# A change to a kernel

A Trainium2 kernel in raw Bass. Each change is traced through the code before it is run; then its result is given, and at the end why.

## The inputs

From the reference program:

~~~python
D_MODEL = 2048
BATCH = 1
SEQ = 256
DEPTH = 1
SSM_WIDTH = D_MODEL // 2
SSM_GROUP = 16
SSM_GROUPS = SSM_WIDTH // SSM_GROUP
SSM_STATE = 64
ATTN_WIDTH = D_MODEL - SSM_WIDTH
HEAD_DIM = 128
N_HEADS = ATTN_WIDTH // HEAD_DIM
DILATED_BRANCHES = ((128, 1), (512, 4), (2048, 16))
FFN_HIDDEN = ((8 * D_MODEL + 3 * 256 - 1) // (3 * 256)) * 256
IN_PROJ_WIDTH = SSM_WIDTH + 3 * ATTN_WIDTH
N_MOD = 6
DT_MIN = 1e-3
DT_MAX = 1e-1
NORM_EPS = 1e-6
MASK_VALUE = -1e30
CHUNK = 64
N_META = 16
D_MIX = D_MODEL
D_POOL = D_MIX // 2
POOL_WINDOWS = (2, 4, 8, 16)
N_POOL_GROUPS = len(POOL_WINDOWS)
POOL_GROUP = D_POOL // N_POOL_GROUPS
D_ATT = D_MIX - D_POOL
N_HEADS_2 = D_ATT // HEAD_DIM
D_IN = D_POOL + 3 * D_ATT + N_HEADS_2
D_FF = ((8 * D_MODEL // 3 + 255) // 256) * 256
Q_BLOCK = 128
EPS = 1e-6
_drawn_inputs = setup_inputs
def setup_inputs(seed=0):
    out = dict(first_inputs(seed))
    for name, value in second_inputs(seed + 1).items():
        if name != "x":
            out[name + "_2"] = value
    return out
def setup_inputs(seed=0):
    import zlib
    import numpy as np
    out = dict(_drawn_inputs(seed))
    spreads = {}
    factors = {'norm1_w': 8.0,
     'ssm_a_re': 64.0,
     'ssm_a_im': 64.0,
     'ssm_log_dt': 64.0,
     'ssm_b_re': 64.0,
     'ssm_b_im': 64.0,
     'ssm_c_re': 64.0,
     'ssm_c_im': 64.0,
     'q_norm_w': 8.0,
     'k_norm_w': 8.0,
     'norm2_w': 8.0,
     'ffn1_norm_2': 11.368,
     'q_norm_2': 128.667,
     'k_norm_2': 101.287,
     'ffn2_norm_2': 10.932,
     'mix_norm_2': 4.001,
     'b_forget_2': 33.024,
     'pool_scale_2': 8.0}
    for name, (base, spread) in spreads.items():
        noise = np.random.default_rng([zlib.crc32(name.encode()), seed]).standard_normal(out[name].shape)
        drawn = base * np.exp(spread * noise) if base else spread * noise
        out[name] = __import__('jax').numpy.asarray(drawn.astype(out[name].dtype))
    for name, factor in factors.items():
        out[name] = (out[name] * factor).astype(out[name].dtype)
    return out
~~~

## The kernel

This version passes the check below. Parts that the changes do not touch are left out, as marked.

~~~python
from contextlib import ExitStack
import numpy as np
import concourse.bass as bass
from concourse import mybir
F32 = mybir.dt.float32
F32R = mybir.dt.float32r
ALU = mybir.AluOpType
ACT = mybir.ActivationFunctionType
AX_X = mybir.AxisListType.X
P = 128
D = 2048
KT = D // P
QUADS = KT // 4
SEQ = 256
META = 16
T = META + SEQ
# ... lines 17 to 19 left out
GROUP = 512
CK = 4
RING = 4
PARTS = (4, 4, 3)
STATES = 64
SSM_TILES = 64 * STATES // P
STEP = 4
STEPS = SEQ // STEP
P_PHI, P_DEC, P_ZRE, P_ZIM, P_ARE, P_AIM, P_ROWS = 0, 1, 2, 3, 4, 8, 12
# ... lines 29 to 36 left out
V_C, V_N1, V_N2, V_F1, V_MIX, V_F2, V_D, V_PS, V_QK = 0, 16, 32, 48, 64, 80, 96, 104, 112
V_ROWS = 116
SHIFT1, SCALE1, GATE1, SHIFT2, SCALE2, GATE2 = 0, 16, 32, 48, 64, 80
C_IDENT, C_ONES, C_ONEHOT, C_END = 0, 128, 256, 256 + HEADS * HEADS
def constants():
    ident = np.eye(P, dtype=np.float32)
# ... lines 43 to 48 left out
    dist, mult, mask = [], [], []
# ... lines 50 to 71 left out
        self.before = {k: tally[k] for k in "SV"}
# ... lines 73 to 86 left out
    def add(name, iters, groups, cpg, order=None):
# ... lines 88 to 105 left out
def build(nc, a, out):
    phases = plan()
    byname = {p.name: p for p in phases}
    order = {p.name: i for i, p in enumerate(phases)}
    stack = ExitStack()
    with stack:
# ... lines 112 to 122 left out
        raw = [at(f"raw{i}", [P, CK, GROUP]) for i in range(RING)]
# ... lines 124 to 126 left out
        res = at("res", [P, KT, T])
# ... lines 128 to 134 left out
        sig = at("sig", [P, 4, T])
        val = at("val", [P, 4, T])
# ... lines 137 to 143 left out
        vecs = at("vecs", [P, V_ROWS])
# ... lines 145 to 151 left out
        ident = const[:, C_IDENT:C_IDENT + P]
        ones = const[:, C_ONES:C_ONES + P]
# ... lines 154 to 160 left out
        acc1 = at("acc1", [P, 8, GROUP], offset=proj_at)
# ... lines 162 to 166 left out
        def over(which, name, shape, dt=F32):
            n = (4 * int(np.prod(shape[1:])) + 63) // 64 * 64
            o = area[which][0]
            area[which][0] += n
            assert area[which][0] <= area[which][1], name
            return at(name, shape, dt, offset=o)
        bb = over("x", "bb", [P, 2, SSM_TILES, 16])
        ctr = over("x", "ctr", [P, 2, SSM_TILES, 16])
        steps = over("x", "steps", [P, STEPS])
        parb = over("x", "parb", [P, 6, SSM_TILES])
        par_at = cursor[0]
        par = at("par", [P, P_ROWS, SSM_TILES])
        wf = at("wf", [P, KT, HEADS], offset=par_at)
        wf_hi = at("wf_hi", [P, KT, HEADS], F32R, offset=par_at + 4 * KT * HEADS)
        wf_lo = at("wf_lo", [P, KT, HEADS], F32R, offset=par_at + 8 * KT * HEADS)
        eb = over("h", "eb", [P, 2, 2, 4, 128])
        cp = over("h", "cp", [P, 2, 4, 160])
        bt = over("h", "bt", [P, 2, 4, 128])
        pm = over("h", "pm", [P, 4, 256])
        tt = over("h", "tt", [P, 4, 128])
        hh = over("h", "hh", [P, 2, 4, STEPS])
        gg = over("q", "gg", [P, 2, 4, STEPS])
        t1 = over("q", "t1", [P, 2, 4, STEPS])
        t2 = over("q", "t2", [P, 2, 4, STEPS])
        cs = over("s", "cs", [P, 4, STEPS])
        sn = over("s", "sn", [P, 4, STEPS])
        fr = over("s", "fr", [P, 4, STEPS])
        kk = over("s", "kk", [P, 4, STEPS])
        ab = over("s", "ab", [P, 4, STEPS])
        dec = over("s", "dec", [P, 4, STEPS])
        pe_ = over("s", "pe_", [P, 2, 192])
        dd = over("s", "dd", [P, P])
        b_nat = over("t", "b_nat", [P, 2, SSM_TILES, 16])
        b_tmp = over("t", "b_tmp", [P, 2, SSM_TILES, 16])
        pre = over("t", "pre", [32, 19, P])
# ... lines 202 to 207 stand in the diff
        vt_at = area["m"][0]
        vt = over("m", "vt", [P, 3, HEADS, P])
        vt2 = at("vt2", [P, 3, 4, P], offset=vt_at)
        win2 = at("win2", [P, 2, 2, T], offset=vt_at + 4 * 3 * 4 * P)
        lg = over("m", "lg", [P, 2, T])
        ex = over("m", "ex", [P, 2, T])
        pn = over("m", "pn", [P, 2, T])
        pt = over("m", "pt", [P, 2, 3 * P])
        area["m"][0] += 256
        rq = at("rq", [HEADS, 5, T], offset=ssq_at)
        rq2 = at("rq2", [HEADS, 4, T], offset=ssq_at)
# ... lines 219 to 221 left out
        st = over("m", "st", [P, 2, 4])
        pw_at = area["m"][0]
        pw = over("m", "pw", [P, 4, 2, 256])
# ... lines 225 to 227 left out
        mult = at("mult", [P, 384], offset=ssq_at)
# ... lines 229 to 231 left out
        causal = over("m", "causal", [P, 416])
        fg_at = area["m"][0]
        fg = over("m", "fg", [HEADS, 4, T])
        fg_r = at("fg_r", [HEADS, 4, T], F32R, offset=fg_at)
        bf = over("m", "bf", [HEADS, 1])
        cq = over("m", "cq", [P, 2, HEADS])
        sq = at("sq", [P, 2, T])
        ps = stack.enter_context(nc.psum_tensor("ps", [P, 8, 512], F32))
        def sem(name):
            return stack.enter_context(nc.semaphore(name))
        raw_landed = [sem(f"raw_landed{i}") for i in range(RING)]
        hi_ready, lo_ready = sem("hi_ready"), sem("lo_ready")
        chunk_done = sem("chunk_done")
        bank_free = [sem("bank_free_a"), sem("bank_free_b")]
        sig_ready, glu_mul, hid_step, hid_ready = sem("sig_ready"), sem("glu_mul"), sem("hid_step"), sem("hid_ready")
        gate_mul, next_hi_ready = sem("gate_mul"), sem("next_hi_ready")
        act_ready = sem("act_ready")
        sq_ready, ssq_ready, ssq_sum = sem("sq_ready"), sem("ssq_ready"), sem("ssq_sum")
        ms_ready, root_ready, norm_val, norm_bias = sem("ms_ready"), sem("root_ready"), sem("norm_val"), sem("norm_bias")
        dve_link, act_link, pool_link = sem("dve_link"), sem("act_link"), sem("pool_link")
# ... lines 252 to 257 stand in the diff
        fr_step, fr_ready, tab_step, tab_ready, dec_ready, dd_ready = (sem(n) for n in (
            "fr_step", "fr_ready", "tab_step", "tab_ready", "dec_ready", "dd_ready"))
        rot_step, g_ready, h_ready, y_ready = (sem(n) for n in ("rot_step", "g_ready", "h_ready", "y_ready"))
        hs_sq, hs_mm, hs_ms, hs_root, hs_rstd, hs_bc, hs_done = (sem(n) for n in (
            "hs_sq", "hs_mm", "hs_ms", "hs_root", "hs_rstd", "hs_bc", "hs_done"))
        hs_read, sel_in, kf_t, kf_copied, bias_in, v_half = (sem(n) for n in ("hs_read", "sel_in", "kf_t", "kf_copied", "bias_in", "v_half"))
        v_t, v_copied = sem("v_t"), sem("v_copied")
        score, logit, negmax, expd, wgt, p_norm, p_t, p_copied, pv, pv_hi, pv_free = (sem(n) for n in (
            "score", "logit", "negmax", "expd", "wgt", "p_norm", "p_t", "p_copied", "pv", "pv_hi", "pv_free"))
        pre_act, pre_pool, par_ready, inverse = sem("pre_act"), sem("pre_pool"), sem("par_ready"), sem("inverse")
        gelu_done, y_split, pool_zero = sem("gelu_done"), sem("y_split"), sem("pool_zero")
        wf_split, wf_in = sem("wf_split"), sem("wf_in")
        norm_tile, res_tile, sq_tile, sum_tile = (sem(n) for n in ("norm_tile", "res_tile", "sq_tile", "sum_tile"))
        tile_done, tile_free = sem("tile_done"), sem("tile_free")
        heads_squared, heads_summed, heads_read, heads_root, heads_rstd, heads_spread, heads_normed = (sem(n) for n in (
            "heads_squared", "heads_summed", "heads_read", "heads_root", "heads_rstd", "heads_spread", "heads_normed"))
        sel_turned = sem("sel_turned")
        fg_mm, fg_step, cq_t, cq_ready = sem("fg_mm"), sem("fg_step"), sem("cq_t"), sem("cq_ready")
        pooled, pmm, pm_val, pm_hi, pm_free = sem("pooled"), sem("pmm"), sem("pm_val"), sem("pm_hi"), sem("pm_free")
        out_t, out_copied, out_done = sem("out_t"), sem("out_copied"), sem("out_done")
# ... lines 278 to 280 left out
        def w_ada(c, col):
            return ada_rows[:, CK * c:CK * c + CK, bass.ds(col, GROUP)]
# ... lines 283 to 309 left out
        def loop(eng, start, end, body):
            if end - start == 1:
                body(start)
            elif end > start:
                with eng.Fori(start, end) as i:
                    body(i)
# ... lines 316 to 318 left out
        def stream(sp, name, head=True, rest=True):
# ... lines 320 to 323 left out
            def body(it, first=False):
                for j in range(p.body):
                    if first and not (head if j < RING else rest):
                        continue
                    if j >= RING:
                        sp.wait_ge(*used(p, it, j - RING))
                    elif not first:
                        sp.wait_ge(*used(p, it - 1, p.body - RING + j))
                    elif prev is not None:
                        sp.wait_ge(*used(prev, prev.iters - 1, prev.body - RING + j))
# ... lines 334 to 339 left out
                    sp.dma_start(raw[j % RING][:, :, :], src_).then_inc(raw_landed[j % RING], 16)
# ... lines 341 to 343 left out
        def landed(eng, p, it, j):
            eng.wait_ge(raw_landed[j % RING], 16 * (p.n0 // RING + j // RING + 1) + it * (16 * p.body // RING))
        def split_hi(act, p, it, j):
# ... lines 347 to 351 left out
            act.activation(w_hi[b][:, :, :], raw[j % RING][:, :, :], ACT.Copy).then_inc(hi_ready, 1)
# ... lines 353 to 357 left out
        def condition(dve, p, it, j, acc, c):
            landed(dve, p, it, j)
            v = p.nth(it, j)
            for t in range(CK):
                w, x = raw[j % RING][:, t, :], cond[:, CK * c + t:CK * c + t + 1]
                if not (isinstance(v, int) and v == 0 and t == 0):
                    dve.wait_ge(acc_step, CK * v + t)
                if c == 0 and t == 0:
                    dve.tensor_scalar(acc, w, x, None, ALU.mult).then_inc(acc_step, 1)
                else:
                    dve.scalar_tensor_tensor(out=acc, in0=w, scalar=x, in1=acc, op0=ALU.mult, op1=ALU.add).then_inc(acc_step, 1)
        def gather(pe, acc, bank_, col):
            for m in range(4):
                mm = pe.matmul(ps[:, bank_, col + m:col + m + 1], acc[:, P * m:P * m + P], ones[:, 0:1], start=True, stop=True,
                               skip_group_check=True)
            mm.then_inc(mod_sum, 1)
        def acc_of(buf, it):
            return buf[:, it, :] if isinstance(it, int) else buf[:, bass.ds(it, 1), :].rearrange("p a n -> p (a n)")
# ... lines 376 to 435 left out
        def products(pe, name, hi, lo, cols, ready, norm=None, beside=None, within=None):
# ... lines 437 to 439 left out
            def body(it, norm=None, within=None):
                for j in range(p.per["S"]):
# ... lines 442 to 447 left out
                    if norm and j == 4:
                        pe.wait_ge(ms_ready, NORMS.index(norm) + 1)
# ... lines 450 to 477 left out
        def norm_pe(pe, name, bank_=0):
            i = NORMS.index(name)
            for g in range(QUADS):
                pe.wait_ge(ssq_ready, QUADS * i + g + 1)
                mm = pe.matmul(ps[:, bank_, 0:T], ones, ssq[:, g, :], start=(g == 0), stop=(g == QUADS - 1))
            mm.then_inc(ssq_sum, 1)
        def root_act(act, name):
            act.wait_ge(ms_ready, NORMS.index(name) + 1)
            act.activation(rstd[:, :], rtmp[:, :], ACT.Sqrt).then_inc(root_ready, 1)
        def norm_act(act, name, shift=None):
# ... lines 488 to 491 left out
            for k in range(KT):
                act.wait_ge(norm_val, KT * n + k + 1)
                act.activation(act_hi[:, k, :], (val, sig)[k // 4 % 2][:, k % 4, :], ACT.Identity, bias=mod[:, shift + k:shift + k + 1]).then_inc(norm_bias, 1)
        def mean_dve(dve, name, bank_=0):
            i = NORMS.index(name)
            dve.wait_ge(ssq_sum, i + 1)
            dve.tensor_scalar(rtmp[:, :], ps[:, bank_, 0:T], 1.0 / D, EPS, ALU.mult, ALU.add).then_inc(ms_ready, 1)
        def root_dve(dve, name):
            i = NORMS.index(name)
            dve.wait_ge(root_ready, i + 1)
            link(dve, "dve", dve.reciprocal(rstd[:, :], rstd[:, :]))
        def norm_dve(dve, name, weight, w0, shift, second):
# ... lines 504 to 507 left out
            for q in range(QUADS):
# ... lines 509 to 515 left out
                for t in range(4):
                    k = 4 * q + t
                    dve.wait_ge(norm_val, KT * n + k + 1)
                    dve.wait_ge(norm_bias, KT * n + k + 1)
# ... lines 520 to 529 left out
        def squares_act(act, q, count, n):
            act.activation(sig[:, :, :], res[:, 4 * q:4 * q + 4, :] if isinstance(q, int) else
                           res[:, bass.ds(4 * q, 4), :], ACT.Square).then_inc(sq_ready, 1)
        def squares_dve(dve, q, count):
            dve.wait_ge(sq_ready, count + 1)
            o = ssq[:, q, :] if isinstance(q, int) else ssq[:, bass.ds(q, 1), :].rearrange("p a n -> p (a n)")
            dve.tensor_reduce(o, sig[:, :, :].rearrange("p t n -> p n t"), AX_X, ALU.add).then_inc(ssq_ready, 1)
# ... lines 537 to 546 left out
        def next_lo(dve, name, q):
            dve.wait_ge(next_hi_ready, QUADS * list(LATER).index(name) + q + 1)
# ... lines 549 to 575 left out
        def copy_out(act, p, it, g):
# ... lines 577 to 591 left out
            act.activation(proj[:, k:k + 4, cols], src, ACT.Copy).then_inc(bank_free[g % 2], 1)
# ... lines 593 to 598 left out
        def gate_act(act, p, it, g):
            if g == 0:
                cols = ffn_cols(p.name)
                q = hid0(p) + it
                if deferred(p):
                    act.wait_ge(bank_free[0], group_index(p, it, 0) + 1)
                    n = cols.stop - cols.start
                    act.activation(sig[:, :, 0:n], sig[:, :, 0:n], ACT.Silu).then_inc(sig_ready, 1)
# ... lines 607 to 609 left out
                act.activation(sig[:, :, 0:cols.stop - cols.start], bank(0, cols), ACT.Silu).then_inc(bank_free[0], 1)
        def deferred(p):
            return not p.name.startswith("ffn1")
        def gate_dve(dve, p, it, g):
# ... lines 614 to 616 left out
            if g == 0 and deferred(p):
                group_done(dve, p, it, 0)
                dve.wait_ge(hid_ready, q)
                dve.tensor_tensor(sig[:, :, 0:n], bank(0, cols), per_token(cols), ALU.mult).then_inc(bank_free[0], 1)
            if g == 1:
# ... lines 622 to 624 left out
                if deferred(p):
                    dve.tensor_tensor(val[:, :, 0:n], bank(1, cols), per_token(cols), ALU.mult).then_inc(bank_free[1], 1)
                    dve.wait_ge(bank_free[1], group_index(p, it, 1) + 1)
                    dve.wait_ge(sig_ready, q - sum(PARTS) + 1)
                    dve.tensor_tensor(val[:, :, 0:n], sig[:, :, 0:n], val[:, :, 0:n], ALU.mult).then_inc(gate_mul, 1)
                    dve.wait_ge(gate_mul, q - sum(PARTS) + 1)
                else:
                    dve.wait_ge(bank_free[0], group_index(p, it, 0) + 1)
                    dve.tensor_tensor(val[:, :, 0:n], sig[:, :, 0:n], bank(1, cols), ALU.mult).then_inc(bank_free[1], 1)
# ... lines 634 to 637 left out
                dve.tensor_copy(hi, val[:, :, 0:n]).then_inc(hid_step, 1)
                dve.wait_ge(hid_step, q + 1)
                dve.tensor_tensor(lo, val[:, :, 0:n], hi.bitcast(F32), ALU.subtract).then_inc(hid_ready, 1)
# ... lines 641 to 661 left out
        def squares_of(count):
            def sq_act(act, p, it, g):
                act.wait_ge(bank_free[g % 2], group_index(p, it, g) + 1)
                q = g + it * p.groups
                if not (isinstance(q, int) and q == 0):
                    act.wait_ge(ssq_ready, count + q)
# ... lines 668 to 673 left out
        def gate2_pe(pe):
            p = byname["ffn1.up0"]
            pe.wait_ge(bank_free[1], group_index(byname["ffn1.down0"], 0, 1))
            for g in range(4):
                pe.wait_ge(acc_step, CK * (p.before["V"] + 4 * g + 4))
# ... lines 679 to 713 left out
        BLOCKS = SSM_TILES // 4
# ... lines 715 to 719 left out
        def power(x, row, n, i):
            return x[:, row:row + n, four(i)].rearrange("p s (t o) -> p t s o", o=1).broadcast_to([P, 4, n, 16])
# ... lines 722 to 731 left out
        def pstep(pool, ins):
            pre_steps[0] += 1
            ins.then_inc(pre_pool, 1)
            pool.wait_ge(pre_pool, pre_steps[0])
        def q_(i):
            return pre[:, i, :]
        def two(ap):
            return ap.rearrange("t (g n) -> t g n", g=2)
        def fused(pool, out, in0, scalar, in1):
            pstep(pool, pool.tensor_scalar(q_(18), in0, scalar, None, ALU.mult))
            pstep(pool, pool.tensor_tensor(out, q_(18), in1, ALU.add))
# ... lines 743 to 748 stand in the diff
            pstep(pool, pool.tensor_tensor(two(q_(2)), two(q_(0)), wide(ldt[:, 2:4]), ALU.mult))
            pstep(pool, pool.tensor_tensor(two(q_(5)), two(q_(1)), wide(ldt[:, 2:4]), ALU.mult))
            pstep(pool, pool.tensor_tensor(q_(13), q_(0), q_(0), ALU.mult))
            pstep(pool, pool.tensor_tensor(q_(17), q_(1), q_(1), ALU.mult))
            pstep(pool, pool.tensor_tensor(q_(13), q_(13), q_(17), ALU.add))
            pstep(pool, pool.tensor_scalar(q_(6), q_(5), float(1 / (2 * np.pi)), MAGIC, ALU.mult, ALU.add))
            pstep(pool, pool.tensor_scalar(q_(6), q_(6), -MAGIC, None, ALU.add))
            fused(pool, q_(7), q_(6), -PI_A, q_(5))
            fused(pool, q_(7), q_(6), -PI_B, q_(7))
            fused(pool, q_(7), q_(6), -PI_C, q_(7))
            pstep(pool, pool.tensor_scalar(q_(7), q_(7), float(1 / (2 * np.pi)), 0.5, ALU.mult, ALU.min))
            pstep(pool, pool.tensor_scalar(q_(7), q_(7), -0.5, None, ALU.max))
            assert pre_steps[0] == TURNS
        def params_act(act):
            act.wait_ge(pre_pool, 2)
            act.activation(pre[:, 3, :], pre[:, 2, :], ACT.Exp).then_inc(pre_act, 1)
            act.activation(pre[:, 4, :], pre[:, 2, :], ACT.Tanh, scale=0.5).then_inc(pre_act, 1)
            act.wait_ge(pre_pool, TURNS)
            act.activation(pre[:, 16, :], pre[:, 7, :], ACT.Abs).then_inc(pre_act, 1)
            act.activation(pre[:, 8, :], pre[:, 7, :], ACT.Sin, scale=TWO_PI).then_inc(pre_act, 1)
            act.activation(pre[:, 10, :], pre[:, 7, :], ACT.Sin, scale=TWO_PI / 2).then_inc(pre_act, 1)
            act.wait_ge(pre_act, 6)
            act.activation(pre[:, 9, :], pre[:, 16, :], ACT.Sin, scale=-TWO_PI, bias=half_pi[0:32, :]).then_inc(pre_act, 1)
        def params_b(pool):
            pool.wait_ge(pre_act, 7)
            pool.wait_ge(inverse, 1)
            pstep(pool, pool.tensor_scalar(q_(18), q_(3), 1.0, None, ALU.add))
            pstep(pool, pool.tensor_tensor(q_(4), q_(18), q_(4), ALU.mult))
            pstep(pool, pool.tensor_tensor(q_(11), q_(4), q_(9), ALU.mult))
            pstep(pool, pool.tensor_tensor(q_(16), q_(10), q_(10), ALU.mult))
            fused(pool, q_(11), q_(16), -2.0, q_(11))
            pstep(pool, pool.tensor_tensor(q_(12), q_(3), q_(8), ALU.mult))
            pstep(pool, pool.tensor_tensor(q_(14), q_(11), q_(0), ALU.mult))
            pstep(pool, pool.tensor_tensor(q_(16), q_(12), q_(1), ALU.mult))
            pstep(pool, pool.tensor_tensor(q_(14), q_(14), q_(16), ALU.add))
            pstep(pool, pool.tensor_tensor(q_(14), q_(14), q_(13), ALU.mult))
            pstep(pool, pool.tensor_tensor(q_(15), q_(12), q_(0), ALU.mult))
            pstep(pool, pool.tensor_tensor(q_(16), q_(11), q_(1), ALU.mult))
            pstep(pool, pool.tensor_tensor(q_(15), q_(15), q_(16), ALU.subtract))
            pstep(pool, pool.tensor_tensor(q_(15), q_(15), q_(13), ALU.mult))
            pstep(pool, pool.tensor_tensor(q_(17), q_(3), q_(9), ALU.mult))
            assert pre_steps[0] == RATIOS
# ... lines 791 to 806 stand in the diff
            pool.wait_ge(mix_in, SSM_IN)
            pool.wait_ge(par_ready, 1)
            def z(i):
                return par[:, i, :].rearrange("p (t o) -> p t o", o=1).broadcast_to([P, SSM_TILES, 16])
            pstep(pool, pool.tensor_tensor(b_tmp[:, 0, :, :], b_nat[:, 0, :, :], z(P_ZRE), ALU.mult))
            pstep(pool, pool.tensor_tensor(b_tmp[:, 1, :, :], b_nat[:, 1, :, :], z(P_ZIM), ALU.mult))
            pstep(pool, pool.tensor_tensor(bb[:, 0, :, :], b_tmp[:, 0, :, :], b_tmp[:, 1, :, :], ALU.subtract))
            pstep(pool, pool.tensor_tensor(b_tmp[:, 0, :, :], b_nat[:, 1, :, :], z(P_ZRE), ALU.mult))
            pstep(pool, pool.tensor_tensor(b_tmp[:, 1, :, :], b_nat[:, 0, :, :], z(P_ZIM), ALU.mult))
            pstep(pool, pool.tensor_tensor(bb[:, 1, :, :], b_tmp[:, 0, :, :], b_tmp[:, 1, :, :], ALU.add))
            def tmp(k):
                return b_tmp[:, 0, 2 * k:2 * k + 2, :].rearrange("p t c -> p (t c)")
            def times(n, x, y):
                pool.tensor_tensor(tmp(0), row(P_ARE + x), row(P_ARE + y), ALU.mult)
                pool.tensor_tensor(tmp(1), row(P_AIM + x), row(P_AIM + y), ALU.mult)
                pool.tensor_tensor(tmp(2), row(P_ARE + x), row(P_AIM + y), ALU.mult)
                pstep(pool, pool.tensor_tensor(tmp(3), row(P_AIM + x), row(P_ARE + y), ALU.mult))
                pool.tensor_tensor(row(P_ARE + n), tmp(0), tmp(1), ALU.subtract)
                pstep(pool, pool.tensor_tensor(row(P_AIM + n), tmp(2), tmp(3), ALU.add))
# ... lines 826 to 828 left out
            for p_, a_ in ((0, P_ARE), (3, P_AIM)):
                for k in range(3):
                    ins = pool.tensor_scalar(parb[:, p_ + k, :], row(a_ + 2 - k), 1.0, None, ALU.mult)
            pstep(pool, ins)
            pstep(pool, pool.tensor_tensor(row(P_DEC), row(P_DEC), row(P_DEC), ALU.mult))
            pstep(pool, pool.tensor_tensor(row(P_DEC), row(P_DEC), row(P_DEC), ALU.mult))
# ... lines 835 to 842 left out
        def ssm_pool(pool):
            params_a(pool)
            params_b(pool)
            pool.wait_ge(x_t, QUADS + 1)
# ... lines 847 to 851 left out
            pool.wait_ge(act_ready, ACT0["norm1"] + QUADS)
            pool.memset(dec[:, :, :], 0.0).then_inc(pool_zero, 1)
            pool.wait_ge(pool_zero, 2)
            pool.wait_ge(pre_pool, PRE_STEPS)
# ... lines 856 to 893 left out
        def c_slots(act, i):
# ... lines 895 to 902 left out
            act.activation(dd[:, :], ident, ACT.Copy, scale=vecs[:, V_D + i:V_D + i + 1]).then_inc(dd_ready, 1)
        def tables(act, i):
# ... lines 905 to 912 left out
            act.activation(cs[:, :, :], ab[:, :, :], ACT.Sin, scale=-TWO_PI, bias=half_pi[:, :]).then_inc(tab_ready, 1)
            src = par[:, P_DEC, four(i)].rearrange("p (t o) -> p t o", o=1).broadcast_to([P, 4, STEPS - 1])
            act.activation(dec[:, :, 1:STEPS], src, ACT.Copy).then_inc(dec_ready, 1)
        def ssm_act(act, m):
            if m == 3:
                act.wait_ge(pool_zero, 2)
                act.wait_ge(pre_pool, PRE_STEPS)
                e_slots(act, 0)
            i, slot = ssm_turn(m, 1)
            if slot == 0 and i < BLOCKS:
# ... lines 923 to 925 left out
                act.activation(bt[:, :, :, :].rearrange("p r t n -> p r (t n)"), ps[:, 5:7, :], ACT.Copy).then_inc(bt_ready, 1)
# ... lines 927 to 978 left out
        def c_powers(dve, i):
            if i:
                dve.wait_ge(c_pow, i)
            else:
                dve.wait_ge(c_ready, 1)
                dve.wait_ge(pool_zero, 2)
                dve.wait_ge(pre_pool, PRE_STEPS)
# ... lines 986 to 989 left out
            dve.tensor_tensor(m3, coeff(ctr, 0, 4, i), power(par, P_AIM, 4, i), ALU.mult).then_inc(c_mul, 1)
# ... lines 991 to 1005 left out
        def small_sums(pe, m, i):
            if i >= 2:
                pe.wait_ge(y_ready, i - 1)
            if m in GATE1_AT:
                g = GATE1_AT.index(m)
                pe.wait_ge(acc_step, CK * (byname["w_in"].before["V"] + 4 * g + 4))
# ... lines 1012 to 1014 left out
        def ssm_pe(pe, m):
# ... lines 1016 to 1029 left out
            if slot == 1:
                if i < BLOCKS:
                    pe.wait_ge(bt_ready, i + 1)
                    pe.wait_ge(bank_free[i // 4], group_index(byname["w_in"], 0, i // 4) + 1)
# ... lines 1034 to 1062 left out
        def heads_act(act, m):
            n = {14: 0, 18: 1, 22: 2, 25: 3}.get(m)
            if n is not None:
                act.wait_ge(bank_free[n % 2], group_index(byname["w_in"], (n + 2) // 2, n % 2) + 1)
                if n:
                    act.wait_ge(hs_mm, n)
                act.activation(proj[:, 24:28, SEQ_COLS], proj[:, 8 + 4 * n:12 + 4 * n, SEQ_COLS], ACT.Square).then_inc(hs_sq, 1)
# ... lines 1070 to 1072 left out
        def sums_act(act, m):
            if m == 29:
                act.wait_ge(hs_mm, 4)
                act.wait_ge(y_mm, BLOCKS - 1)
                act.activation(hs[:, 0, :], ps[:, 7, SEQ + 32:SEQ + 64], ACT.Copy).then_inc(hs_read, 1)
# ... lines 1078 to 1099 left out
        with block:
            @block.sync
            def _(sp):
                sp.dma_start(vin[V_C:V_C + 16, :], a["c"].rearrange("a (t p) -> (a t) p", p=P)).then_inc(vec_in, 16)
                for row, nm in ((V_N1, "norm1_w"), (V_N2, "norm2_w"), (V_F1, "ffn1_norm_2"), (V_MIX, "mix_norm_2"), (V_F2, "ffn2_norm_2")):
                    sp.dma_start(vin[row:row + 16, :], a[nm].rearrange("a (t p) -> (a t) p", p=P)).then_inc(vec_in, 16)
# ... lines 1106 to 1110 left out
                stream(sp, "ada1")
# ... lines 1112 to 1115 left out
            def _(act):
                act.dma_start(const[:, :], a["const"]).then_inc(const_in, 16)
                act.dma_start(xin[:, :, :], a["x"][0].rearrange("(t p) n -> p t n", p=P)).then_inc(x_in, 16)
                act.dma_start(metain[:, :], a["meta_tokens_2"]).then_inc(x_in, 16)
                for r, nm in enumerate(("ssm_a_re", "ssm_a_im")):
                    act.dma_start(pre[:, r, :], a[nm][0].rearrange("(t g) n -> t (g n)", g=2)).then_inc(mix_in, 16)
                act.dma_start(ldt[:, 0:2], a["ssm_log_dt"][0].rearrange("(t g) -> t g", g=2)).then_inc(mix_in, 16)
                act.dma_start(steps[:, :], a["steps"][:, 0:STEPS]).then_inc(mix_in, 16)
                act.wait_ge(vec_t, 2)
                act.activation(vecs[:, :], ps[:, 7, 0:V_ROWS], ACT.Copy).then_inc(vec_copied, 1)
                act.wait_ge(vec_t, 2)
# ... lines 1127 to 1132 stand in the diff
                    act.activation(res[:, 4 * q:4 * q + 4, SEQ_COLS],
                                   ps[:, b:b + 2, :].rearrange("p b (t n) -> p (b t) n", n=SEQ), ACT.Copy).then_inc(res_in, 1)
# ... lines 1135 to 1152 stand in the diff
                               ACT.Copy).then_inc(pre_act, 1)
                act.wait_ge(c_turned, 1)
                for r in range(2):
                    for h in range(2):
                        src = ps[half_rows(h), 2 * r:2 * r + 2, :].rearrange("p b (i q) -> p (b i) q", q=32)[:, :, 16 * h:16 * h + 16]
                        ins = act.activation(ctr[half_rows(h), r, :, :], src, ACT.Copy, scale=(1.0, -1.0)[r])
                ins.then_inc(c_ready, 1)
                params_turned(act)
                root_act(act, "norm1")
                flush = run_phase(act, "w_in", split_hi, bind(act, copy_out), lambda: norm_act(act, "norm1", 0), peel=4,
                                  beside=lambda m: (sums_act(act, m), ssm_act(act, m), heads_act(act, m)))
                ssm_act(act, 32)
                split_hi(act, byname["glu"], 0, 0)
                flush()
            @block.gpsimd
            def _(pool):
# ... lines 1169 to 1186 stand in the diff
                                         op0=ALU.mult, op1=ALU.mult)
                dve.tensor_scalar(qk_gain[:, 2:3], vecs[:, V_QK + 2:V_QK + 3], scale, None, ALU.mult)
                dve.tensor_copy(qk_gain[:, 3:4], vecs[:, V_QK + 3:V_QK + 4])
                dve.wait_ge(mod_sum, 8)
                dve.wait_ge(pre_pool, PRE_STEPS)
                dve.tensor_tensor(mod[:, 0:32], ps[:, 5, 0:32], bada[:, 0:32], ALU.add).then_inc(bank_free[1], 1)
                dve.wait_ge(bank_free[1], 1)
                dve.tensor_scalar(gain[:, :], mod[:, 16:32], 1.0, None, ALU.add).then_inc(bank_free[0], 1)
                dve.wait_ge(bank_free[0], 1)
                link(dve, "dve", dve.tensor_tensor(gain[:, :], gain[:, :], vecs[:, V_N1:V_N1 + 16], ALU.mult))
                run_phase(dve, "w_in", split_lo, nothing, lambda second: norm_dve(dve, "norm1", gain, 0, 0, second), gate1_acc(dve), norm=True,
# ... lines 1198 to 1200 left out
                split_lo(dve, byname["glu"], 0, 0)
# ... lines 1202 to 1204 left out
            def _(pe):
                pe.wait_ge(const_in, 16)
                pe.wait_ge(vec_in, 16 * 13)
                pe.transpose(ps[:, 7, 0:V_ROWS], vin[:, :], ident[0:V_ROWS, 0:V_ROWS]).then_inc(vec_t, 1)
                pe.transpose(ps[:, 7, P:P + 96], badain[:, :], ident[0:96, 0:96]).then_inc(vec_t, 1)
                pe.wait_ge(x_in, 32)
                for q in range(QUADS):
                    if q >= 2:
                        pe.wait_ge(res_in, q - 1)
                    for t in range(4):
                        for h in range(2):
                            mm = pe.transpose(ps[:, 2 * (q % 2) + t // 2, (t % 2) * SEQ + P * h:(t % 2) * SEQ + P * h + P],
                                              xin[:, h, P * (4 * q + t):P * (4 * q + t) + P], ident)
                    mm.then_inc(x_t, 1)
# ... lines 1219 to 1242 stand in the diff
                gather(pe, accg1[:, 1, :], 7, SEQ + 28)
        UNITS = [(h, qt) for h in range(HEADS) for qt in range(2)]
        def spread_pe(pe, h):
            if h:
                pe.wait_ge(hs_done, h)
            pe.matmul(ps[:, 5, 0:SEQ], sel[:, h, :], rq[:, 4, 0:SEQ], start=True, stop=True).then_inc(hs_bc, 1)
        def normed_dve(dve, h):
            dve.wait_ge(hs_bc, h + 1)
            x = proj[:, 16 + h, SEQ_COLS]
            dve.scalar_tensor_tensor(out=x, in0=x, scalar=qk_gain[:, 1:2], in1=ps[:, 5, 0:SEQ], op0=ALU.mult, op1=ALU.mult).then_inc(hs_done, 1)
        def factors_pe(pe):
            pe.wait_ge(hs_rstd, 1)
            for s_ in range(2):
                mm = pe.transpose(ps[0:HEADS, 5, P * s_:P * s_ + P], hs[:, 4, 16 + 8 * s_:24 + 8 * s_], ident)
            mm.then_inc(kf_t, 1)
        def factors_act(act):
            act.wait_ge(kf_t, 1)
            act.activation(rq[:, 4, 0:SEQ], ps[0:HEADS, 5, 0:SEQ], ACT.Copy).then_inc(kf_copied, 1)
        def v_pe(pe, groups):
            for g in groups:
# ... lines 1263 to 1265 left out
                for h in range(h0, h0 + 4):
                    c = 128 * (h - h0)
                    mm = pe.transpose(ps[:, 6 + g % 2, c:c + P], proj[:, 24 + h, META + P * kt:META + P * kt + P], ident)
# ... lines 1269 to 1272 left out
        def v_act(act):
            for g in (2, 3):
                act.wait_ge(v_t, g + 1)
                act.activation(*v_copy(g), ACT.Copy).then_inc(v_copied, 1)
# ... lines 1277 to 1287 left out
        def unit_pe(pe, k):
            if k in SPREAD1:
                spread_pe(pe, SPREAD1[k])
            if k in SCORE1:
                i = SCORE1[k]
                h, qt, n, keys, qs = unit(i)
# ... lines 1294 to 1296 left out
                pe.matmul(ps[:, 4, 0:n], proj[:, 8 + h, qs], proj[:, 16 + h, keys], start=True, stop=True).then_inc(score, 1)
            if k in TURN1:
                i = TURN1[k]
                h, qt, n, keys, qs = unit(i)
# ... lines 1301 to 1305 left out
            if k in WEIGH1:
                i = WEIGH1[k]
                h, qt, n, keys, qs = unit(i)
# ... lines 1309 to 1313 left out
        def unit_act(act, k):
            if k in TURN1:
                i = TURN1[k]
                h, qt, n, keys, qs = unit(i)
# ... lines 1318 to 1320 left out
                act.activation(pt[:, i % 2, 0:n], ps[:, 6, 0:n], ACT.Copy).then_inc(p_copied, 1)
            if k in WEIGH1:
                i = WEIGH1[k]
                h, qt, n, keys, qs = unit(i)
                act.wait_ge(pv, i + 1)
                act.activation(act_hi[:, 8 + h, qs], ps[:, 7, 0:P], ACT.Copy).then_inc(pv_hi, 1)
            if k in SCORE1:
                i = SCORE1[k]
                h, qt, n, keys, qs = unit(i)
# ... lines 1330 to 1333 left out
        def unit_dve(dve, k):
            if k in SCORE1:
                i = SCORE1[k]
                h, qt, n, keys, qs = unit(i)
# ... lines 1338 to 1351 left out
            if k in WEIGH1:
                i = WEIGH1[k]
                h, qt, n, keys, qs = unit(i)
                dve.wait_ge(pv_hi, i + 1)
                dve.tensor_tensor(act_lo[:, 8 + h, qs], ps[:, 7, 0:P], act_hi[:, 8 + h, qs].bitcast(F32), ALU.subtract).then_inc(pv_free, 1)
            if k in SCORE1:
                i = SCORE1[k]
                h, qt, n, keys, qs = unit(i)
# ... lines 1360 to 1426 left out
        def first_act(act):
            glu, p = byname["glu"], byname["w_out"]
            at_ = [j for j, kind in enumerate(p.order) if kind == "S"]
            for n in range(1, 20):
# ... lines 1431 to 1438 left out
                if n in (13, 14, 17):
                    g = {13: 0, 14: 1, 17: 2}[n]
                    act.wait_ge(*first_free(g))
                    act.wait_ge(*((ssq_ready, QUADS + g) if g else (glu_mul, 2)))
# ... lines 1443 to 1505 left out
        def mix_pe(pe, m):
            if m == 2:
                norm_pe(pe, "mix_2", 4)
            if m == 5:
                pe.wait_ge(wf_split, 2)
                pe.wait_ge(ms_ready, NORMS.index("mix_2") + 1)
# ... lines 1512 to 1654 left out
        def mix_dve(dve, m):
# ... lines 1656 to 1704 left out
            if m == 7:
                dve.wait_ge(act_link, 3)
                link(dve, "dve", dve.scalar_tensor_tensor(out=fg[:, 0, :], in0=fg[:, 0, :], scalar=0.0, in1=fg[:, 1, :], op0=ALU.min, op1=ALU.subtract))
                dve.tensor_tensor_scan(fg[:, 2, :], ones[0:HEADS, 0:1].broadcast_to([HEADS, T]), fg[:, 0, :], 0.0, ALU.mult, ALU.add).then_inc(fg_step, 1)
# ... lines 1709 to 1735 left out
        def mix_act(act, m):
            at_ = m - 1
            if m == 1:
                act.wait_ge(wf_in, 16)
                act.activation(wf_hi[:, :, :], wf[:, :, :], ACT.Copy).then_inc(wf_split, 1)
            if at_ in TURN_V_AT:
                for g in TURN_V_AT[at_]:
# ... lines 1743 to 1745 left out
                    act.activation(vt2[0:r, kt, :, :], ps[0:r, 6 + kt % 2, :].rearrange("p (h n) -> p h n", h=4), ACT.Copy).then_inc(v_copied, 1)
            if at_ in TURN_AT:
# ... lines 1748 to 1752 left out
                act.activation(pt[0:META, u % 2, 2 * P:3 * P], ps[0:META, 6, 2 * P:3 * P], ACT.Copy).then_inc(p_copied, 1)
            if at_ in WEIGH_AT:
                h, qt, u, keys, n = mix_unit(WEIGH_AT[at_])
                act.wait_ge(pv, u + 1)
                act.activation(proj_r[:, 8 + h, META + P * qt:META + P * qt + P], ps[:, 7, 0:P], ACT.Copy).then_inc(pv_hi, 1)
            if m in (5, 9, 17, 21):
# ... lines 1759 to 1763 left out
                act.activation(head_sq[:, :, mix_cols(g)], proj[:, MIX_TILES[g]:MIX_TILES[g] + 4, mix_cols(g)], ACT.Square).then_inc(heads_squared, 1)
            if at_ == 5:
# ... lines 1766 to 1768 left out
                act.activation(fg[:, 1, :], fg[:, 1, :], ACT.Exp, scale=-1.0).then_inc(act_link, 1)
                act.wait_ge(act_link, 2)
                act.activation(fg[:, 1, :], fg[:, 1, :], ACT.Ln, bias=1.0).then_inc(act_link, 1)
            if at_ == 9:
                act.wait_ge(cq_t, 1)
                act.activation(cq[:, :, :], ps[:, 4, 0:2 * HEADS].rearrange("p (t h) -> p t h", t=2), ACT.Copy).then_inc(cq_ready, 1)
# ... lines 1775 to 1806 left out
        def mix_sp(sp):
            p, q = byname["w_in_2"], byname["w_out_2"]
            win_, wout = rows(a["w_in_2"][0], 0, D), rows(a["w_out_2"][0], 0, D)
            for m in range(48):
                sp.wait_ge(lo_ready, p.before["S"] + m - RING + 1)
# ... lines 1812 to 1816 left out
                sp.dma_start(raw[m % RING][:, :, :], src).then_inc(raw_landed[m % RING], 16)
                if m == 5:
                    sp.wait_ge(act_ready, ACT0["mix_2"] + QUADS)
# ... lines 1820 to 1833 left out
        def out_squares(act, g):
            act.wait_ge(*out_free(g))
            if g:
                act.wait_ge(ssq_ready, 16 + g)
# ... lines 1838 to 1886 left out
        def glu_act(act, p, it, g):
# ... lines 1888 to 1890 left out
            act.activation(sig[:, :, 0:SEQ], ps[:, 2 * g:2 * g + 2, :].rearrange("p b (q n) -> p (b q) n", q=2), ACT.Tanh, scale=0.5).then_inc(bank_free[g], 1)
        def glu_dve(dve, p, it, g):
            dve.wait_ge(bank_free[g], group_index(p, it, g) + 1)
            s_ = slice(4 * g, 4 * g + 4)
# ... lines 1895 to 1903 left out
        def scale2_pe(pe, m):
# ... lines 1905 to 1907 left out
            for g in {14: (0, 1, 2), 15: (3,)}.get(m, ()):
                pe.wait_ge(acc_step, CK * (p.before["V"] + 4 * g + 4))
# ... lines 1910 to 1921 left out
        def last_squares(act):
            p = byname["w_out"]
            act.wait_ge(ssq_ready, 2 * QUADS - 1)
            for m in range(4):
                act.wait_ge(*((res_tile, m + 1) if m < 3 else first_free(3)))
                act.activation(sig[:, m, :], res[:, 12 + m, :], ACT.Square).then_inc(sq_tile if m < 3 else sq_ready, 1)
# ... lines 1928 to 1939 left out
        with block:
# ... lines 1941 to 1964 left out
            def _(act):
# ... lines 1966 to 1976 left out
                for n in range(8):
                    h, g = divmod(n, 4)
                    act.wait_ge(out_t, n + 1)
                    act.activation(outb[:, h, GROUP * g:GROUP * g + GROUP], ps[:, n, :], ACT.Copy).then_inc(out_copied, 1)
# ... lines 1981 to 1999 left out
            def _(pe):
# ... lines 2001 to 2007 left out
                for g in range(QUADS - 1):
                    pe.wait_ge(ssq_ready, QUADS + g + 1)
                    pe.matmul(ps[:, 4, 0:T], ones, ssq[:, g, :], start=(g == 0), stop=False)
                for m in range(4):
                    pe.wait_ge(*((sq_tile, m + 1) if m < 3 else (sq_ready, 2 * QUADS)))
                    pe.matmul(ps[:, 4, 0:T], ones, sig[:, m, :], start=False, stop=(m == 3)).then_inc(*((ssq_ready, 1) if m == 2 else (ssq_sum, 1) if m == 3 else (sum_tile, 1)))
# ... lines 2014 to 2047 left out
~~~

## The check

Each version is built for the chip and then run in the instruction-level simulator with its race detector on. The run must end, and the outputs must be finite and agree with the reference within bounds. A version can fail by a data race, a semaphore race, a deadlock, NaN or inf, wrong values, a read of memory that it has not written, or a refusal by the build. The simulator fills memory that was never written with NaN and refuses most reads of bytes that still belong to an earlier tile. The race detector takes semaphore waits and drains, with what follows from them, as order. Queue order serves between TensorE's matmuls and transposes, except in the row-tile case below; on another engine it does not order a compute instruction's write after an earlier compute instruction's read, whatever the distance. It also counts as data races, when nothing orders them, two engines on one PSUM bank and 32-partition quadrant, reads included; two matmuls from different row tiles of one tiling mode into one bank and quadrant; and two Pool instructions in which different Q7 cores both read or both write the same 16 partitions, the cores being counted from each operand's start partition. A wait on an engine's compute instruction covers its earlier compute instructions. Most reads of SBUF or PSUM bytes last written under another tensor's name are refused, padding included.

## Change 1, to the kernel above

~~~diff
--- before.py
+++ after.py
@@ -202,6 +202,7 @@
         ldt = over("t", "ldt", [32, 4])
         c_nat = over("t", "c_nat", [P, 2, 8, STATES])
         cd = over("t", "cd", [P, 16, 2, STATES])
+        cond32 = over("t", "cond32", [P, KT, 32])
         area["m"] = [hid_at, two_at + 8704]
         sel = over("m", "sel", [HEADS, HEADS, P])
         sel_r = at("sel_r", [HEADS, HEADS, P], F32R, offset=area["m"][0] - 4 * HEADS * P)
@@ -252,6 +253,7 @@
         const_in, vec_in, x_in, mix_in = sem("const_in"), sem("vec_in"), sem("x_in"), sem("mix_in")
         x_t, vec_t, vec_copied, cond_ready, mod_ready = sem("x_t"), sem("vec_t"), sem("vec_copied"), sem("cond_ready"), sem("mod_ready")
         res_in, acc_step, mod_sum, mod_read = (sem(n) for n in ("res_in", "acc_step", "mod_sum", "mod_read"))
+        acc_copied, cond_zero = sem("acc_copied"), sem("cond_zero")
         par_t, c_turned, c_ready = (sem(n) for n in ("par_t", "c_turned", "c_ready"))
         e_mul, e_pow, e_slot, c_mul, c_pow, c_slot = (sem(n) for n in ("e_mul", "e_pow", "e_slot", "c_mul", "c_pow", "c_slot"))
         bt_ps, bt_ready, k_ps, t_ready, s_ready, y_mm = (sem(n) for n in ("bt_ps", "bt_ready", "k_ps", "t_ready", "s_ready", "y_mm"))
@@ -743,6 +745,7 @@
         def params_a(pool):
             def wide(x):
                 return x.rearrange("t (g o) -> t g o", o=1).broadcast_to([32, 2, STATES])
+            pool.memset(cond32[:, :, :], 0.0).then_inc(cond_zero, 1)
             pstep(pool, pool.memset(half_pi[:, :], HALF_PI))
             pool.wait_ge(mix_in, 16 * 4)
             pool.wait_ge(pre_act, 1)
@@ -791,16 +794,16 @@
         TURNS, RATIOS = 16, 32
         def params_pe(pe):
             pe.wait_ge(pre_pool, RATIOS)
-            pe.wait_ge(res_in, QUADS + 1)
+            pe.wait_ge(ms_ready, 1)
             for n, s_ in enumerate((7, 3, 14, 15, 17, 12)):
-                mm = pe.transpose(ps[:, 6, 32 * n:32 * n + 32], pre[:, s_, :], ident[0:32, 0:32])
+                mm = pe.transpose(ps[:, 4, T + 32 * n:T + 32 * n + 32], pre[:, s_, :], ident[0:32, 0:32])
             mm.then_inc(par_t, 1)
         def params_turned(act):
             act.wait_ge(par_t, 1)
-            act.activation(par[:, P_ZRE:P_ZRE + 3, :], ps[:, 6, 64:160].rearrange("p (s t) -> p s t", s=3), ACT.Copy)
-            act.activation(row(P_AIM), ps[:, 6, 160:192], ACT.Copy)
-            act.activation(row(P_PHI), ps[:, 6, 0:32], ACT.Copy, scale=float(STEP))
-            act.activation(row(P_DEC), ps[:, 6, 32:64], ACT.Copy).then_inc(par_ready, 1)
+            act.activation(par[:, P_ZRE:P_ZRE + 3, :], ps[:, 4, T + 64:T + 160].rearrange("p (s t) -> p s t", s=3), ACT.Copy)
+            act.activation(row(P_AIM), ps[:, 4, T + 160:T + 192], ACT.Copy)
+            act.activation(row(P_PHI), ps[:, 4, T:T + 32], ACT.Copy, scale=float(STEP))
+            act.activation(row(P_DEC), ps[:, 4, T + 32:T + 64], ACT.Copy).then_inc(par_ready, 1)
         def row(r):
             return par[:, r, :]
         def params_c(pool):
@@ -1127,6 +1130,8 @@
                 act.activation(bada[:, :], ps[:, 7, P:P + 96], ACT.Copy).then_inc(vec_copied, 1)
                 act.wait_ge(vec_copied, 1)
                 act.activation(cond[:, :], vecs[:, V_C:V_C + 16], ACT.Silu).then_inc(cond_ready, 1)
+                act.wait_ge(cond_zero, 1)
+                act.activation(cond32[:, :, 0], vecs[:, V_C:V_C + 16], ACT.Silu).then_inc(cond_ready, 1)
                 for q in range(QUADS):
                     act.wait_ge(x_t, q + 1)
                     b = 2 * (q % 2)
@@ -1135,18 +1140,21 @@
                 act.wait_ge(x_t, QUADS + 1)
                 act.activation(res[:, :, 0:META], ps[:, 6, 0:KT * META].rearrange("p (t n) -> p t n", n=META),
                                ACT.Copy).then_inc(res_in, 1)
+                act.wait_ge(res_in, QUADS + 1)
+                def squares(qs):
+                    for q in qs:
+                        v = (sig, val)[q % 2]
+                        if q >= 2:
+                            act.wait_ge(ssq_ready, q - 1)
+                        act.activation(v[:, :, :], res[:, 4 * q:4 * q + 4, :], ACT.Square).then_inc(sq_ready, 1)
+                squares((0, 1))
                 act.wait_ge(mix_in, 16 * 4)
                 act.activation(ldt[:, 2:4], ldt[:, 0:2], ACT.Exp).then_inc(pre_act, 1)
                 for r, nm in enumerate(("ssm_b_re", "ssm_b_im")):
                     act.dma_start(b_nat[:, r, :, :], a[nm][0].rearrange("(t g) n c -> (g n) t c", g=2)).then_inc(mix_in, 16)
+                squares((2, 3))
                 for r, nm in enumerate(("ssm_c_re", "ssm_c_im")):
                     act.dma_start(c_nat[:, r, :, :], a[nm][0].rearrange("(i g) c n -> (g c) i n", g=8)).then_inc(mix_in, 16)
-                act.wait_ge(res_in, QUADS + 1)
-                for q in range(QUADS):
-                    v = (sig, val)[q % 2]
-                    if q >= 2:
-                        act.wait_ge(ssq_ready, q - 1)
-                    act.activation(v[:, :, :], res[:, 4 * q:4 * q + 4, :], ACT.Square).then_inc(sq_ready, 1)
                 params_act(act)
                 act.wait_ge(mix_in, SSM_IN)
                 act.activation(cd[:, :, :, :], c_nat[:, :, :, :].rearrange("p r i (o n) -> p (r i) o n", o=1).broadcast_to([P, 16, 2, STATES]),
@@ -1169,18 +1177,15 @@
                 ssm_pool(pool)
             @block.vector
             def _(dve):
-                dve.wait_ge(cond_ready, 1)
-                def ada_body(it):
-                    for j in range(4):
-                        condition(dve, byname["ada1"], it, j, acc_of(acc1, it), j)
-                ada_body(0)
-                ada_body(1)
-                dve.wait_ge(pre_pool, 6)
-                dve.reciprocal(q_(13), q_(13)).then_inc(inverse, 1)
-                loop(dve, 2, 5, ada_body)
-                mean_dve(dve, "norm1", 4)
-                root_dve(dve, "norm1")
-                loop(dve, 5, 8, ada_body)
+                for g in range(8):
+                    dve.wait_ge(acc_step, 4 * CK * (g + 1))
+                    dve.tensor_copy(acc1[:, g, :], ps[:, 7 - g % 2, :]).then_inc(acc_copied, 1)
+                    if g == 2:
+                        dve.wait_ge(pre_pool, 6)
+                        dve.reciprocal(q_(13), q_(13)).then_inc(inverse, 1)
+                    if g == 3:
+                        mean_dve(dve, "norm1", 4)
+                        root_dve(dve, "norm1")
                 dve.wait_ge(vec_copied, 2)
                 scale = float(P) ** -0.5
                 dve.scalar_tensor_tensor(out=qk_gain[:, 1:2], in0=vecs[:, V_QK:V_QK + 1], scalar=scale, in1=vecs[:, V_QK + 1:V_QK + 2],
@@ -1219,24 +1224,42 @@
                 for t in range(KT):
                     mm = pe.transpose(ps[:, 6, META * t:META * t + META], metain[:, P * t:P * t + P], ident[0:META, 0:META])
                 mm.then_inc(x_t, 1)
-                for q in range(QUADS):
-                    pe.wait_ge(sq_ready, q + 1)
-                    for t in range(4):
-                        mm = pe.matmul(ps[:, 4, 0:T], ones, (sig, val)[q % 2][:, t, :], start=(q == 0 and t == 0), stop=(q == QUADS - 1 and t == 3))
-                        if t == 2 and q == QUADS - 1:
-                            mm.then_inc(ssq_ready, 1)
-                    mm.then_inc(ssq_ready if q < QUADS - 1 else ssq_sum, 1)
-                pe.wait_ge(res_in, QUADS)
-                pe.wait_ge(pre_act, 8)
-                for r in range(2):
-                    for i in range(BLOCKS):
-                        mm = pe.transpose(ps[:, 2 * r + i // 4, P * (i % 4):P * (i % 4) + P], cd[:, 8 * r + i, :, :].rearrange("p d n -> p (d n)"), ident)
-                mm.then_inc(c_turned, 1)
+                def square_sums(qs):
+                    for q in qs:
+                        pe.wait_ge(sq_ready, q + 1)
+                        for t in range(4):
+                            mm = pe.matmul(ps[:, 4, 0:T], ones, (sig, val)[q % 2][:, t, :], start=(q == 0 and t == 0), stop=(q == QUADS - 1 and t == 3))
+                            if t == 2 and q == QUADS - 1:
+                                mm.then_inc(ssq_ready, 1)
+                        mm.then_inc(ssq_ready if q < QUADS - 1 else ssq_sum, 1)
+                def c_turns():
+                    pe.wait_ge(res_in, QUADS)
+                    pe.wait_ge(pre_act, 8)
+                    for r in range(2):
+                        for i in range(BLOCKS):
+                            mm = pe.transpose(ps[:, 2 * r + i // 4, P * (i % 4):P * (i % 4) + P], cd[:, 8 * r + i, :, :].rearrange("p d n -> p (d n)"), ident)
+                    mm.then_inc(c_turned, 1)
+                pe.wait_ge(cond_ready, 2)
                 for g in range(8):
-                    pe.wait_ge(acc_step, 4 * CK * (g + 1))
-                    gather(pe, acc1[:, g, :], 5, 4 * g)
-                    if g == 3:
+                    if g == 1:
+                        pe.wait_ge(res_in, QUADS + 1)
+                    if g >= 2:
+                        pe.wait_ge(acc_copied, g - 1)
+                    for j in range(4):
+                        landed(pe, byname["ada1"], g, j)
+                        for t in range(CK):
+                            pe.matmul(ps[32 * t:32 * t + 32, 7 - g % 2, :], cond32[:, CK * j + t, :], raw[j % RING][:, t, :],
+                                      start=(j == 0), stop=(j == 3)).then_inc(acc_step, 1)
+                    if g:
+                        pe.wait_ge(acc_copied, g)
+                        gather(pe, acc1[:, g - 1, :], 5, 4 * (g - 1))
+                    if g < 2:
+                        square_sums((2 * g, 2 * g + 1))
+                    if g == 4:
+                        c_turns()
                         params_pe(pe)
+                pe.wait_ge(acc_copied, 8)
+                gather(pe, acc1[:, 7, :], 5, 28)
                 products(pe, "w_in", act_hi, act_lo, SEQ_COLS, counted(act_ready, ACT0["norm1"]), beside=lambda m: ssm_pe(pe, m))
                 pe.wait_ge(y_ready, BLOCKS)
                 pe.wait_ge(acc_step, CK * (byname["w_in"].before["V"] + 32))
~~~

### Trace

1. The hunks, in order.
 - Hunk 1 adds `cond32` [P, 16, 32] F32, 2048 bytes per partition, at the end of area "t".
 - Hunk 2 adds semaphores `acc_copied` and `cond_zero`.
 - Hunk 3 adds a Pool memset of `cond32`.
 - Hunk 4 moves the six parameter transposes and their ACT reads from bank 6 to bank 4, columns `T` on, and waits `ms_ready` in place of `res_in`.
 - Hunk 5 adds an ACT Silu into `cond32[:, :, 0]`.
 - Hunk 6 splits the ACT squares into (0, 1) and (2, 3) around the `ldt` Exp and the b DMAs.
 - Hunk 7 replaces the DVE `condition` loop by eight PSUM copies into `acc1`.
 - Hunk 8 puts the ada1 products on PE, banks 7 and 6, with gathers, square sums and turns interleaved.

2. Space and bytes of `cond32`. Area "t" held 4096 + 4096 + 9728 + 64 + 4096 + 8192 = 30272 bytes and now holds 32320. The limit of "t" is set in lines left out, so the total cannot be compared, nor can overlap with another tensor there be checked. Within the printed lines `pool.memset(cond32[:, :, :], 0.0)` writes all its bytes under its own name, then ACT writes column 0 after `act.wait_ge(cond_zero, 1)`. PE reads after `pe.wait_ge(cond_ready, 2)`, and only the second Silu brings that to 2. No unwritten read follows.

3. Is the arithmetic the same? For group g, chunk j, tile t, the stationary is `cond32[:, CK * j + t, :]` [128, 32], the moving operand `raw[..][:, t, :]` [128, 512], and the output partitions 32t to 32t+31 of one bank. Row 32t gets the sum over j of cond(4j+t) times w; the other 31 rows get zero. `gather` multiplies by `ones[:, 0:1]`, summing all 128 rows, so the four partial sums add up to the full 16-tile product. The old code summed by partition and gathered alike. The values agree.

4. Do the four open groups clear each other? `start=(j == 0)` is given for t = 0..3 in one bank. The Trainium skill, page on PSUM, says a first matmul clears the bank over the 32-partition quadrants it writes, and that groups in different quadrants are independent. Each t owns one quadrant. The starts 0, 32, 64, 96 are column tile positions, and the output of 512 fp32 is one bank. All have K = 128, thus one row tile. Legal and independent.

5. `acc_step` counts. Each matmul adds 1: 16 per group, 128 in all. The old code gave `CK` per chunk, 4 × 4 × 8 = 128. DVE waits 16 at g = 0, 64 at g = 3, 128 at g = 7. Do PE and later DVE increments race? `condition` in a later phase first waits `CK * v + t`, with v at least 32, thus 128, so the PE increments come first. It also orders the later DVE read of `cond`, since PE had waited on `cond_ready`, whose second increment covers the first. The removed `dve.wait_ge(cond_ready, 1)` is thereby replaced.

6. Ring. `landed(pe, byname["ada1"], g, j)` takes the same indices the DVE passed. The stream's `used` body is left out; the matmul increments give the same total after each chunk, and the skill's TensorE page says matmuls complete in program order, so a count of 4(v+1) still means chunk v was read.

7. Banks 7 and 6. g = 0 writes bank 7, which held the vec transposes. ACT reads both parts before the `cond32` Silu, so `cond_ready` 2 covers those reads. g = 1 writes bank 6, holding the meta transposes; `pe.wait_ge(res_in, QUADS + 1)` covers ACT's read. g = 2 returns to bank 7 after `acc_copied` 1, g = 3 to bank 6 after 2, g = 7 to bank 6 after 6. Each wait is the copy out of that very bank. DVE reads bank 7 while PE is in 6, in 5 for the gather, in 4 for the square sums and the parameter transposes, or in 0 to 3 for the c turns. No shared bank.

8. Gather of g−1: `pe.wait_ge(acc_copied, g)` means copies 0..g−1 finished, so `acc1[:, g - 1, :]` is written. Gathers 0..6 run inside the loop and 7 after `acc_copied` 8, so `mod_sum` reaches 8 for DVE's read of bank 5. Closed.

9. Bank 4. Square sums occupy columns 0..271, open from g = 0 through g = 1; no other write to bank 4 falls between. DVE reads them at g = 3 after `ssq_sum` 1. The transposes wait `ms_ready` 1, so that read is finished, and they use columns 272 to 463, under 512. ACT reads them after `par_t`. Could a later PE user of bank 4 collide with ACT's read? The read precedes `root_act` on ACT. `products` takes `counted(act_ready, ACT0["norm1"])`, and norm1 follows the root, `root_ready` and DVE's normalisation, so the order follows if that wait heads the phase; its body is left out.

10. Squares. ACT squares 0 and 1 into `sig` and `val` after `res_in` 5. Square 2 waits `ssq_ready` 1, square 3 waits 2; PE raises these after g = 0's products. q = 3, t = 2 raises 4 and t = 3 raises `ssq_sum`. The totals are as before.

11. Deadlock around the root. DVE at g = 3 copies (`acc_copied` 4), means, then waits `root_ready`. ACT reaches `root_act` only after `c_turned` and `par_t`. PE gives those at g = 4, needing `acc_copied` 3, then 4, both raised before DVE's wait. `c_turns` needs `pre_act` 8: Exp 1, Exp and Tanh 3, Abs and two Sin 6, Sin 7, cd 8, needing `pre_pool` 16, which needs nothing from DVE. `params_pe` needs `pre_pool` 32, thus `inverse`, which DVE gives at g = 2, before its block. `ms_ready` comes before the root wait. The chain opens.

12. Earlier cycle? PE's first square wait at g = 0 needs ACT past `x_t` 5, which PE raised before the loop. ACT's `cond_zero` needs only Pool's first instruction. The `mix_in` wait of 64 is met by four DMAs issued earlier by ACT; b and c DMAs are issued after it, so no foreign increment can meet it.

13. Operands. Pool touches only SBUF; the ACT output `cond32[:, :, 0]` is [128, 16] with step 32, legal; DVE's copy has one PSUM input. `acc1` keeps its old address and is read last by PE before `mod_sum` 8, as in the old order.

14. Weighing. No printed line shows a fault. What remains open is the unseen limit and neighbours of area "t", and the left-out bodies of `used` and `products`. The riskiest new access is g = 2's overwrite of bank 7 beside the DVE copy, closed by `pe.wait_ge(acc_copied, g - 1)`. The forecast is a pass.

Verdict before the run: it passes the check (chance of passing: 80 in 100).

### Result

The version passed the check. It also gave the right result on a Trainium2 chip.

## Why change 1 passed

A near version failed with a data race:

~~~text
PsumBankConflict: PSUM bank conflict (core 0): PE WRITE(ps) and the earlier DVE READ(ps) both use PSUM bank 4, partitions 0-31, and nothing orders them: the earlier instruction is DVE instruction #6 and engine PE is only synchronized with DVE instructions through #5.
Prior Instruction I-1337 : DVE TensorScalarPtr wait:S[ssq_sum]>=1 out=[dt.float32@rtmp_67_set:[[272, 128], [1, 272]]] in=[dt.float32@ps_set+2048:[[4096, 128], [1, 272]], 0.00048828125, 0.000001] op0=AluOpType.mult reverse0=False op1=AluOpType.add reverse1=False apply_transpose=False is_tensor_scalar_addr=False is_scalar_tensor_tensor=False is_tensor_tensor_scan=False negate_second_output=False  update:S[ms_ready]++1
[cut]
~~~

From that version to this one:

~~~diff
--- before.py
+++ after.py
@@ -795,5 +795,5 @@
         def params_pe(pe):
             pe.wait_ge(pre_pool, RATIOS)
-            pe.wait_ge(res_in, QUADS + 1)
+            pe.wait_ge(ms_ready, 1)
             for n, s_ in enumerate((7, 3, 14, 15, 17, 12)):
                 mm = pe.transpose(ps[:, 4, T + 32 * n:T + 32 * n + 32], pre[:, s_, :], ident[0:32, 0:32])
~~~

The place that could break most easily is bank 4. DVE's `mean_dve(dve, "norm1", 4)` reads `ps[:, 4, 0:T]`, columns 0 to 271, and `params_pe` now transposes into columns 272 to 463 of the same bank and quadrants. Disjoint columns give no safety: by the check's stated rule, and by the Trainium skill's PSUM page, the unit is bank and 32-partition quadrant.

At g = 4 PE has waited `acc_copied` 4 before `params_pe`. On DVE the order is copies 0, 1, 2, the reciprocal, copy 3, then the mean: instructions #1 to #6. `acc_copied` 4 and `inverse` therefore reach only #5, and the mean is #6, exactly as the message says ("through #5").

The near version waited `res_in` there, which ACT increments and which says nothing of the mean. `pe.wait_ge(ms_ready, 1)` waits for the mean's own increment. The wait cannot deadlock: the mean needs `ssq_sum`, raised by PE in g = 1, and DVE issues it before waiting on `root_ready`.

In the kernel before the change the transposes went to bank 6, so they did not meet the mean's read.

The trace in hindsight. The forecast was right. Step 9 decided it: "The transposes wait `ms_ready` 1, so that read is finished" is the line whose absence the near run punished. Step 11 showed that this wait adds no cycle. Steps 2 (limit of area "t"), 6 (the body of `used`) and 9 (the body of `products`) rested on left-out lines; the pass settles these doubts for the simulator, and the correct chip result agrees for that run. Step 14 named the bank 7 overwrite as the riskiest access; the near run shows bank 4 to be a narrow one too.

To carry over. When transposes are moved into free columns of a PSUM bank that another engine still reads, count that engine's instructions up to the read and check that a wait in the writing engine's queue covers that very instruction, not merely the one before it.
